# A change to a kernel

A Trainium2 kernel in raw Bass. Each change is traced through the code before it is run; then its result is given, and at the end why.

## The inputs

From the reference program:

~~~python
D_MODEL = 1024
BATCH = 1
SEQ = 1024
DEPTH = 2
DEC_BATCH = 8
DEC_SEQ = 16
PAST_LEN = 2048
CHUNK = 64
N_MIXERS = 2
N_CONV_LAYERS = (DEPTH + 1) // 2
N_HGRN_LAYERS = DEPTH // 2
CONV_K = 31
HG_HEADS = 8
HG_DK = D_MODEL // HG_HEADS
HG_DV = D_MODEL // HG_HEADS
HG_BLOCK = 16
D_FF = 2816
FFN_K = 3
EPS = 1e-6
kernel_name = 'hybrid_conformer_hgrn2_stream_step'
_drawn_inputs = setup_inputs
def setup_inputs(seed: int = 0) -> dict:
    key = jax.random.key(seed)
    ks = iter(jax.random.split(key, 32))
    def nrm(shape, scale):
        return jax.random.normal(next(ks), shape, jnp.float32) * scale
    D, F = D_MODEL, D_FF
    NC, NH = N_CONV_LAYERS, N_HGRN_LAYERS
    return {
        'x_prompt': nrm((BATCH, SEQ, D), 1.0),
        'x_sample': nrm((DEC_BATCH, DEC_SEQ, D), 1.0),
        'cache_conv': nrm((NC, DEC_BATCH, CONV_K - 1, D), 0.5),
        'state_hgrn': nrm((NH, DEC_BATCH, HG_HEADS, HG_DK, HG_DV), 0.5),
        'cache_ffn': nrm((DEPTH, DEC_BATCH, FFN_K - 1, 2 * F), 1.0),
        'norm_mix_w': 1.0 + nrm((DEPTH, D), 0.02),
        'norm_ffn_w': 1.0 + nrm((DEPTH, D), 0.02),
        'norm_final_w': 1.0 + nrm((D,), 0.02),
        'cv_w_pw1': nrm((NC, D, 2 * D), D ** -0.5),
        'cv_b_pw1': nrm((NC, 2 * D), 0.02),
        'cv_w_dw': nrm((NC, CONV_K, D), CONV_K ** -0.5),
        'cv_b_dw': nrm((NC, D), 0.02),
        'cv_ln_g': 1.0 + nrm((NC, D), 0.02),
        'cv_ln_b': nrm((NC, D), 0.02),
        'cv_w_pw2': nrm((NC, D, D), D ** -0.5),
        'cv_b_pw2': nrm((NC, D), 0.02),
        'hg_w_in': nrm((NH, D, 4 * D), D ** -0.5),
        'hg_lb_logits': nrm((NH, D), 0.5),
        'hg_norm_w': 1.0 + nrm((NH, D), 0.02),
        'hg_w_o': nrm((NH, D, D), D ** -0.5),
        'ff_w_up': nrm((DEPTH, D, 2 * F), D ** -0.5),
        'ff_b_up': nrm((DEPTH, 2 * F), 0.02),
        'ff_w_dw': nrm((DEPTH, FFN_K, 2 * F), FFN_K ** -0.5),
        'ff_b_dw': nrm((DEPTH, 2 * F), 0.02),
        'ff_w_down': nrm((DEPTH, F, D), F ** -0.5),
        'ff_b_down': nrm((DEPTH, D), 0.02),
    }
def setup_inputs(seed=0):
    import zlib
    import numpy as np
    out = dict(_drawn_inputs(seed))
    spreads = {}
    factors = {'norm_final_w': 8.2,
     'cv_ln_g': 2.974,
     'cv_ln_b': 3.327,
     'hg_norm_w': 22.359,
     'cv_b_pw2': 2.715,
     'ff_b_dw': 3.55,
     'ff_b_down': 2.781}
    for name, (base, spread) in spreads.items():
        noise = np.random.default_rng([zlib.crc32(name.encode()), seed]).standard_normal(out[name].shape)
        drawn = base * np.exp(spread * noise) if base else spread * noise
        out[name] = __import__('jax').numpy.asarray(drawn.astype(out[name].dtype))
    for name, factor in factors.items():
        out[name] = (out[name] * factor).astype(out[name].dtype)
    return out
~~~

## The kernel

This version passes the check below. Parts that the changes do not touch are left out, as marked.

~~~python
from contextlib import ExitStack
import concourse.bass as bass
from concourse import mybir
ALU = mybir.AluOpType
ACT = mybir.ActivationFunctionType
F32 = mybir.dt.float32
F32R = mybir.dt.float32r
U8 = mybir.dt.uint8
P = 128
D = 1024
SEQ = 1024
NB, NS = 8, 16
T = SEQ + NB * NS
KD = D // P
CONV_K = 31
PE_TAPS = 9
HIST = CONV_K - 1
FF = 2816
FT = FF // P
FGROUPS = FT // 2
HEADS = 8
EPS = 1e-6
NCH = 3
CW = T // NCH
LAST_PROMPT = SEQ - 2 * CW
# ... lines 26 to 31 stand in the diff
U_PW2 = U_PW1 + 2 * KD
U_F0 = U_PW2 + KD
U_HG = U_F0 + FFN_UNITS
U_WO = U_HG + HG_BIGS
U_F1 = U_WO + KD
UNITS = U_F1 + FFN_UNITS
T_PW1 = 0
T_LN = T_PW1 + 3 * KD
T_PW2 = T_LN + 2
T_F0 = T_PW2 + KD
T_HG = T_F0 + FFN_TILES
T_F1 = T_HG + KD
TILES = T_F1 + FFN_TILES
M_N0, M_F0, M_HG = 0, 3, 6
M_F1 = M_HG + 3
M_FIN = M_F1 + 3
P_N0, P_LN, P_F0, P_HG, P_WO, P_F1 = (KD * n for n in range(6))
Q_N0, Q_F0, Q_HG, Q_F1, Q_FIN = (KD * n for n in range(5))
(C_MIX0, C_MIX1, C_FFN0, C_FFN1, C_FIN, C_BA, C_BG, C_BDW, C_LNG, C_LNB, C_BPW2, C_BD0, C_BD1,
# ... lines 51 to 63 left out
STORED, W_OF_HEAD0, W_STEP = {("F", 0): U_HG, ("Q", 0): U_HG + 1}, U_HG + 8, 5
for _h in range(HEADS):
    STORED["V", _h] = U_HG + (2 if _h == 0 else 5 * _h + 1)
    STORED["G", _h] = STORED["V", _h] + 1
    if _h:
        STORED["F", _h], STORED["Q", _h] = U_HG + 5 * _h - 1, U_HG + 5 * _h
# ... lines 70 to 84 left out
def raw_count(u):
    twice = len([v for v in range(U_WO, min(u, U_F1 - 1) + 1) if v % 2 == u % 2])
    return 16 * (u // 2 + 1 + twice)
class Count:
    def __init__(self, sem):
        self.sem, self.n, self.i, self.per = sem, 0, 0, 0
# ... lines 91 to 96 left out
        self.i, self.per, self.start = i, per, self.n
    def leave(self, times):
        assert self.n - self.start == self.per, (self.n - self.start, self.per)
        self.n = self.start + self.per * times
        self.i = self.per = 0
def build(nc, d_w, d_x, d_par, d_taps, d_ffp, d_fhist, d_chist, d_state, d_const, d_mask,
          o_y, o_convp, o_convs, o_hgp, o_hgs, o_ffn):
    with ExitStack() as ctx:
        def sb(name, shape, dt=F32):
            return ctx.enter_context(nc.sbuf_tensor(name, shape, dt))
        def sem(name):
            return ctx.enter_context(nc.semaphore(name))
        X = sb("X", [P, KD, T])
        XH = sb("XH", [P, KD, T], F32R)
        XL = sb("XL", [P, KD, T], F32R)
        WRAW = sb("WRAW", [P, 2, 1024])
        WH = sb("WH", [P, 2, 1024], F32R)
        WL = sb("WL", [P, 2, 1024], F32R)
        RSTD = sb("RSTD", [P, T])
        PAR = sb("PAR", [P, NPAR, KD])
        CONST = sb("CONST", [P, 2 * P + NB])
        IDENT = CONST[:, 0:P]
        ONES = CONST[:, P:2 * P]
        ROWM = CONST[:, 2 * P:2 * P + NB]
        SMALL = sb("SMALL", [P, 2 + 2 * KD + TCH])
        EPSC = SMALL[:, 0:1]
        LB = SMALL[:, 1:1 + KD]
# ... lines 124 to 131 stand in the diff
        GL = sb("GL", [P, 2, T], F32R)
        at = [0]
        def cut(*shape, of=None):
            n = 1
            for s in shape:
                n *= s
            of, size = (ARENA, ARENA_F) if of is None else (of, ARENA_F + 4 * T)
            v = of[:, at[0]:at[0] + n]
            at[0] += n
            assert at[0] <= size, at[0]
# ... lines 142 to 147 left out
        DIAG = cut(PE_TAPS, P)
        at[0] = 0
        EXT = 2 + SEQ + NB * (2 + NS)
        CE = EXT - 2
        SQ = cut(2, T)
        ACC = cut(T)
        at[0] = 0
        U = cut(2, EXT)
        C = cut(2, EXT)
        GT = cut(T)
        FHIST = cut(2 * FT, 2 * NB)
        UOUT = cut(2 * FT, 2 + 2 * NB)
# ... lines 160 to 165 stand in the diff
        FG = cut(T, of=HGA)
        TOT = cut(T, of=HGA)
        GATE = cut(T, of=HGA)
        VF_FLAT = cut(T, of=HGA)
        VF = VF_FLAT.rearrange("p (c t) -> p c t", c=TCH)
        VT = cut(TCH, P, of=HGA)
# ... lines 172 to 178 left out
        XKEPT = nc.dram_tensor("x_kept", [KD, P, T], F32, kind="Internal").ap()
# ... lines 180 to 189 left out
        def small(what):
            p = small_place(what)
            return FLAT[:, SMALL_AT[p]:SMALL_AT[p] + (SEQ if p else T)]
# ... lines 193 to 198 left out
        raw_ld = [sem("raw_ld0"), sem("raw_ld1")]
        w_hi = sem("w_hi")
        w_split = sem("w_split")
        ps_full = sem("ps_full")
# ... lines 203 to 205 left out
        x_in = [sem(f"x_in{m}") for m in range(KD)]
# ... lines 207 to 211 left out
        state_in, state_out = sem("state_in"), sem("state_out")
        mask_in = sem("mask_in")
        outs = sem("outs")
        eps_rdy = sem("eps_rdy")
        lb_in, lb_exp = sem("lb_in"), sem("lb_exp")
        dv = sem("dv")
# ... lines 218 to 223 stand in the diff
        glu_done = sem("glu_done")
        diag_rdy = sem("diag_rdy")
        yc_rdy = sem("yc_rdy")
        ysq_rdy = sem("ysq_rdy")
        ysq_used = sem("ysq_used")
        yn_rdy = sem("yn_rdy")
# ... lines 230 to 233 left out
        g_rdy = sem("g_rdy")
        g_hi = sem("g_hi")
# ... lines 236 to 250 left out
        def full(eng, n, i=0, per=0):
            eng.wait_ge(ps_full, lin(i, per, n + 1))
# ... lines 253 to 259 left out
            eng.wait_ge(a_full, big_no(what, h) + 1)
        def emptied_big(eng, what, h):
            eng.wait_ge(a_free, big_no(what, h) + 1)
        def unit_tile(u):
            def ffn(x, t0):
# ... lines 265 to 272 stand in the diff
                return T_PW2 + u - U_PW2
            if u < U_HG:
                return ffn(u - U_F0, T_F0)
            if u < U_F1:
                assert u >= U_WO, u
                return T_HG + u - U_WO
            return ffn(u - U_F1, T_F1)
        block = ctx.enter_context(nc.Block())
        @block.sync
        def _(sp):
            def load(u, s):
                sp.dma_start(WRAW[:, s, :], d_w[u]).then_inc(raw_ld[s], 16)
            sp.dma_start(X[:, 0, :], d_x[0]).then_inc(x_in[0], 16)
            load(0, 0)
            for m in range(1, KD):
                sp.dma_start(X[:, m, :], d_x[m]).then_inc(x_in[m], 16)
            load(1, 1)
            def stretch(first, last):
                with sp.Fori(first // 2, last // 2) as i:
                    for s in range(2):
# ... lines 293 to 299 stand in the diff
                sp.dma_start(WRAW[:, u % 2, :], d_w[STORED[big]]).then_inc(raw_ld[u % 2], 16)
            for m in range(KD):
                u, cols = U_WO + m, slice(m * P, (m + 1) * P)
                sp.wait_ge(w_split, u - 1)
                of_heads = WRAW[:, u % 2, :].rearrange("p (h c) -> p h c", h=HEADS)
                sp.dma_start(of_heads[:, 0:HEADS - 1, :],
# ... lines 306 to 312 stand in the diff
                s = u % 2
                pool.wait_ge(raw_ld[s], lin(i, 8 * per, raw_count(u)))
                if U_HG <= u - 2 < U_WO:
                    pool.wait_ge(a_full, u - 2 - U_HG + 1)
                elif used is None and u >= 2:
                    used = (unit_tile(u - 2) + 1, 0)
                if used is not None:
                    pool.wait_ge(ps_full, lin(i, used[1], used[0]))
                one = WRAW[:, s, 0:1]
                nc.gpsimd.tensor_tensor(PAD, one, one, ALU.mult)
                nc.gpsimd.tensor_copy(WH[:, s, :], WRAW[:, s, :]).then_inc(w_hi, 1)
                pool.wait_ge(w_hi, lin(i, per, u + 1))
                nc.gpsimd.tensor_tensor(WL[:, s, :], WRAW[:, s, :], WH[:, s, :].bitcast(F32),
                                        ALU.subtract).then_inc(w_split, 1)
# ... lines 327 to 329 left out
            def square(q0, m):
# ... lines 331 to 333 left out
                else:
                    pool.wait_ge(sq_add, q0 + m)
                    nc.gpsimd.tensor_tensor(ACC, ACC, SQ[:, m % 2, :], ALU.add).then_inc(sq_add, 1)
            def loop(first, times, u, per_u, per_t):
                with pool.Fori(first, times) as i:
                    for k in range(per_u):
                        v = u + k + per_u * first
                        before = unit_tile(v - 2) + 1 - per_t * first
                        assert unit_tile(v - 2 + per_u) + 1 - per_t * (first + 1) == before
                        split(u + k, i, per_u, (before, per_t))
            def ffn(u0):
                for u in range(u0 + 2, u0 + 7):
                    split(u)
                loop(1, FGROUPS - 1, u0 + 1, 6, 12)
                for u in range(u0 + 1 + 6 * (FGROUPS - 1), u0 + FFN_UNITS):
                    split(u)
# ... lines 350 to 355 left out
            for u in range(U_PW2 - 2, U_PW2):
                split(u)
            split(U_PW2)
            split(U_PW2 + 1)
            for m in range(KD - 1):
                split(U_PW2 + 2 + m)
                square(Q_F0, m)
            square(Q_F0, KD - 1)
            split(U_F0 + 1)
            ffn(U_F0)
            split(U_HG)
            squares(Q_HG)
            split(U_HG + 1)
            for u in range(U_HG + 2, U_F1):
                split(u)
            split(U_F1)
            squares(Q_F1)
            split(U_F1 + 1)
            ffn(U_F1)
            squares(Q_FIN)
        @block.tensor
        def _(pe):
# ... lines 378 to 384 stand in the diff
                        pe.wait_ge(x_lo, lows + k + 1)
                    for q, (w, x) in enumerate(((wh, xh), (wh, xl), (wl, xh))):
# ... lines 387 to 400 stand in the diff
                    if m0 + c >= 2:
                        pe.wait_ge(mb_free, m0 + c - 1)
# ... lines 403 to 409 stand in the diff
                        if m % 4 == 0:
                            pe.wait_ge(w_split, lin(j, per_u, v + 1))
                        free_slot(n + m, j, per_n)
# ... lines 413 to 429 stand in the diff
            big(T_PW1 + 1, U_PW1 + 1)
            def taps(c, i=0, per=0):
                n = pw1_tile("C", c)
                glu = GLU[:, bass.ds(lin(i, per, c), 1), :].rearrange("p a t -> p (a t)")
                glu_str = glu[:, HIST + SEQ:].rearrange("p (b s) -> p b s", b=NB)
# ... lines 435 to 438 left out
                for k in range(PE_TAPS):
                    diag, first, last = DIAG[:, k, :], k == 0, k == PE_TAPS - 1
                    for q in range(2):
                        nc.tensor.matmul(two[:, q, :], diag, glu[:, k + q * CW:k + (q + 1) * CW],
                                         start=first, stop=last)
                    nc.tensor.matmul(rest, diag, glu[:, k + 2 * CW:k + SEQ], start=first, stop=last)
# ... lines 445 to 447 left out
                ins.then_inc(ps_full, 1)
            def convolved(c, i=0, per=0):
                big(pw1_tile("G", c + 1), U_PW1 + 2 * c + 2, i, 3 * per, 2 * per)
                taps(c, i, per)
                big(pw1_tile("V", c + 1), U_PW1 + 2 * c + 3, i, 3 * per, 2 * per)
            with pe.Fori(0, (KD - 2) // 2) as i:
# ... lines 454 to 463 left out
            ins.then_inc(ps_full, 1)
            free_slot(T_LN + 1)
            for k in range(KD):
                pe.wait_ge(ysq_rdy, k + 1)
                for c in range(NCH):
                    ins = nc.tensor.matmul(ps_bank(T_LN + 1, c), ONES, SQ[:, k % 2, third(c)],
# ... lines 470 to 476 stand in the diff
                s = (U_HG + a) % 2
                if k0 == 0:
                    pe.wait_ge(w_split, U_HG + a + 1)
                    if a:
                        pe.wait_ge(a_free, a)
                    else:
                        emptied(pe, T_HG - 2)
                for k in range(k0, k1):
                    if lows is not None:
                        pe.wait_ge(x_lo, lows + k + 1)
# ... lines 487 to 494 left out
            def take(what, h):
# ... lines 496 to 500 left out
                else:
                    emptied(pe, T_HG - 1)
# ... lines 503 to 564 left out
            part("F", 0, 0, KD, lows=P_HG)
# ... lines 566 to 655 left out
            def projected(m, k0, k1):
                u = U_WO + m
                s = u % 2
                if k0 == 0:
                    pe.wait_ge(w_split, u + 1)
# ... lines 661 to 665 left out
                    else:
                        free_slot(T_HG + m)
                for k in range(k0, k1):
                    if m == 0:
                        pe.wait_ge(x_lo, P_WO + k + 1)
                    wh, wl = WH[:, s, k * P:(k + 1) * P], WL[:, s, k * P:(k + 1) * P]
                    for q, (w, x) in enumerate(((wh, XH), (wh, XL), (wl, XH))):
                        for c in range(NCH):
# ... lines 674 to 679 stand in the diff
            sums(HEADS - 1)
            projected(0, 2, 4)
            spread(HEADS - 1)
            projected(0, 4, KD)
            for m in range(1, KD):
                projected(m, 0, KD)
            ffn(T_F1, U_F1, M_F1, Q_F1, P_F1, FT)
            stats(M_FIN, Q_FIN)
        @block.scalar
        def _(act):
            A = nc.scalar.activation
            ac = Count(av)
            def split_x(q0, p0, gain, source, late=None):
                def high(m):
# ... lines 694 to 708 stand in the diff
                    A(RSTD[:, third(c)], MB[:, (m0 + c) % 2, 0:CW], ACT.Sqrt, bias=EPSC, scale=1.0 / D
                      ).then_inc(mb_free, 1)
            act.dma_start(PAR[:], d_par).then_inc(const_in, 16)
            act.dma_start(CONST[:], d_const).then_inc(const_in, 16)
            act.dma_start(TAPS, d_taps).then_inc(hist_in, 16)
            act.wait_ge(lb_in, 1)
            A(OMLB, LB, ACT.Exp).then_inc(lb_exp, 1)
            act.wait_ge(eps_rdy, 1)
            split_x(Q_N0, P_N0, C_MIX0, lambda m: act.wait_ge(x_in[m], 16))
# ... lines 718 to 721 left out
            def diagonals(c, i=0, per=0):
                if per or c:
                    full(act, pw1_tile("C", c - 1), i, 3 * per)
                for k in range(PE_TAPS):
                    ins = A(DIAG[:, k, :], IDENT, ACT.Identity,
                            scale=TAPS[:, k, bass.ds(lin(i, per, c), 1)])
                ins.then_inc(diag_rdy, 1)
            def sigmoid(c, i=0, per=0):
# ... lines 730 to 732 left out
                A(xc, xc, ACT.Sigmoid, bias=PAR[:, C_BG, cc]).then_inc(glu_sig, 1)
# ... lines 734 to 742 left out
            with act.Fori(0, (KD - 2) // 2) as i:
# ... lines 744 to 754 left out
            full(act, T_LN)
            A(pieces(RSTD[:]), ps(T_LN), ACT.Copy, scale=1.0 / D).then_inc(ps_free[T_LN % 2], 1)
            for k in range(KD):
# ... lines 758 to 760 left out
                A(SQ[:, k % 2, :], X[:, k, :], ACT.Square).then_inc(ysq_rdy, 1)
            full(act, T_LN + 1)
            A(pieces(RSTD[:]), ps(T_LN + 1), ACT.Sqrt, bias=EPSC, scale=1.0 / D
              ).then_inc(ps_free[(T_LN + 1) % 2], 1)
            for k in range(KD):
                act.wait_ge(yn_rdy, k + 1)
                ac.inc(A(X[:, k, :], X[:, k, :], ACT.Silu, bias=PAR[:, C_LNB, k:k + 1],
                         scale=PAR[:, C_LNG, k:k + 1]))
                act.wait_ge(av, ac.now())
                A(XH[:, k, :], X[:, k, :], ACT.Copy).then_inc(x_hi, 1)
            for m in range(KD):
                act.wait_ge(x_lo, P_LN + m + 1)
                act.dma_start(X[:, m, :], d_x[m]).then_inc(x_in[m], 16)
            def x_final(t):
                return lambda m: emptied(act, t - KD + m)
            def ffn(layer, t0, m0, q0, p0, gain, g0, late=None):
                x_final(t0)(0)
                act.dma_start(FHIST, d_fhist[layer]).then_inc(fpar_in, 16)
                act.dma_start(FFP, d_ffp[layer]).then_inc(fpar_in, 16)
                split_x(q0, p0, gain, x_final(t0), late)
                rms(m0)
                act.wait_ge(tab_rdy, layer + 1)
                def tap(n, slot, half, i, per_n, per_s, gates, per_g):
                    emptied(act, n, i, per_n)
                    act.wait_ge(g_rdy, lin(i, per_g, gates)) if per_g or gates else None
                    at = bass.ds(lin(i, per_s, slot), 1) if per_s else slice(slot, slot + 1)
                    A(C[:, half, 0:CE], U[:, half, 2:EXT], ACT.Identity, bias=CB[:, at],
                      scale=FFP[:, at, FW2:FW2 + 1].rearrange("p a b -> p (a b)")).then_inc(tap_done, 1)
                    bias = FFP[:, at, FBU:FBU + 1].rearrange("p a b -> p (a b)")
                    A(UOUT[:, at, 0:2].rearrange("p a b -> p (a b)"), U[:, half, SEQ:SEQ + 2], ACT.Identity, bias=bias)
                    ac.inc(A(UOUT[:, at, 2:].rearrange("p a (b s) -> p (a b) s", b=NB),
                             U[:, half, 2 + SEQ:].rearrange("p (b s) -> p b s", b=NB)[:, :, NS:NS + 2],
                             ACT.Identity, bias=bias))
                def silu(f, i, per):
                    act.wait_ge(ca_done, lin(i, per, f + 1))
                    A(C[:, 0, 0:CE], C[:, 0, 0:CE], ACT.Silu).then_inc(silu_done, 1)
                def high(f, i, per, done, per_t):
# ... lines 798 to 818 stand in the diff
                with act.Fori(0, FGROUPS - 1) as j:
                    ac.enter(j, 4)
                    group(j, False)
                    ac.leave(FGROUPS - 1)
# ... lines 823 to 829 stand in the diff
            split_x(Q_HG, P_HG, C_MIX1, x_kept)
            rms(M_HG)
            act.wait_ge(ffn_out, 16)
            act.dma_start(VM, d_mask).then_inc(mask_in, 16)
            def load_state(h):
# ... lines 835 to 837 left out
            def sigmoid_f(h):
                emptied_big(act, "F", h)
                A(FG, FG, ACT.Sigmoid).then_inc(f_sig, 1)
            def tokens(what, h, dst):
                full_small(act, what, h)
                A(flat(dst), small(what), ACT.Copy).then_inc(s_free[small_place(what)], 1)
            def root(h):
                full_small(act, "SUM", h)
                A(R9, small("SUM")[:, 0:TCH], ACT.Sqrt, bias=EPSC, scale=1.0 / P
                  ).then_inc(s_free[small_place("SUM")], 1)
            def gate_of(h):
                emptied_big(act, "G", h)
                A(GATE, GATE, ACT.Silu).then_inc(gate_silu, 1)
# ... lines 851 to 855 left out
            def output_of(h):
                full_small(act, "O", h)
                A(flat(OSQ), small("O"), ACT.Square).then_inc(osq_rdy, 1)
                if h == 0:
                    act.wait_ge(kept, 16 * KD)
                A(X[:, h, :], small("O"), ACT.Copy).then_inc(s_free[small_place("O")], 1)
            def output_high(k):
                act.wait_ge(o_rdy, k + 1)
                A(XH[:, k, :], X[:, k, :], ACT.Copy).then_inc(x_hi, 1)
# ... lines 865 to 885 left out
            for k in range(HEADS - 3, HEADS - 1):
                output_high(k)
            root(HEADS - 1)
            output_high(HEADS - 1)
            for m in range(KD):
# ... lines 891 to 897 stand in the diff
                act.wait_ge(y_rdy, m + 1)
                act.dma_start(o_y[m], X[:, m, :]).then_inc(outs, 16)
            act.wait_ge(outs, 16 * KD)
            act.wait_ge(ffn_out, 32)
        @block.vector
        def _(dve):
            V = nc.vector
            dc = Count(dv)
            def mine():
                dve.wait_ge(dv, dc.now())
# ... lines 908 to 911 left out
            dc.inc(V.reciprocal(LB, OMLB))
            mine()
            dc.inc(V.tensor_tensor(OMLB, OMLB, LB, ALU.mult))
            mine()
            dc.inc(V.tensor_tensor(LB, OMLB, OMLB, ALU.subtract))
            mine()
            dc.inc(V.tensor_scalar(OMLB, LB, -1.0, 1.0, ALU.mult, ALU.add))
            def low(p0, gain, m):
                dve.wait_ge(x_hi, p0 + m + 1)
                V.scalar_tensor_tensor(out=XL[:, m, :], in0=X[:, m, :], scalar=PAR[:, gain, m:m + 1],
                                       in1=XH[:, m, :].bitcast(F32), op0=ALU.mult, op1=ALU.subtract
                                       ).then_inc(x_lo, 1)
            def rstd(m0):
                for c in range(NCH):
                    dve.wait_ge(mb_free, m0 + c + 1)
                    dc.inc(V.reciprocal(RSTD[:, third(c)], RSTD[:, third(c)]))
# ... lines 928 to 931 left out
            def scaled_apart(n, prompt, streams):
# ... lines 933 to 936 left out
                V.tensor_tensor(streams, ps_streams(n), RSTD[:, SEQ:T].rearrange("p (b s) -> p b s", b=NB),
                                ALU.mult).then_inc(ps_free[n % 2], 1)
            for m in range(KD):
                low(P_N0, C_MIX0, m)
            rstd(M_N0)
            dc.inc(V.memset(GLU[:, :, 0:HIST], 0.0))
            dve.wait_ge(hist_in, 16 * (KD + 1))
            def glu_parts(c, i, per):
# ... lines 945 to 947 left out
                return (cc, xc, xc[:, SEQ:T].rearrange("p (b s) -> p b s", b=NB), glu,
                        glu[:, HIST + SEQ:].rearrange("p (b s) -> p b s", b=NB))
            def gate_in(c, i=0, per=0):
                n = pw1_tile("G", c)
                full(dve, n, i, 3 * per)
                scaled(n, glu_parts(c, i, per)[1])
            def glu_of(c, i=0, per=0):
                cc, xc, x_str, glu, g_str = glu_parts(c, i, per)
                g_new, n = glu[:, HIST:HIST + SEQ], pw1_tile("V", c)
                full(dve, n, i, 3 * per)
# ... lines 958 to 961 left out
                V.scalar_tensor_tensor(out=g_new, in0=g_new, scalar=bias, in1=xc[:, 0:SEQ],
                                       op0=ALU.add, op1=ALU.mult)
                V.scalar_tensor_tensor(out=g_str[:, :, HIST:], in0=g_str[:, :, HIST:], scalar=bias,
                                       in1=x_str, op0=ALU.add, op1=ALU.mult).then_inc(glu_done, 1)
            def convolve(c, i=0, per=0):
                cc, xc, x_str, glu, g_str = glu_parts(c, i, per)
                dve.wait_ge(glu_done, lin(i, per, c + 1))
                for k in range(PE_TAPS, CONV_K):
# ... lines 970 to 972 left out
                    for dst, src in ((xc[:, 0:SEQ], glu[:, k:k + SEQ]), (x_str, g_str[:, :, k:k + NS])):
                        if k == PE_TAPS:
                            dc.inc(V.tensor_scalar(dst, src, w, PAR[:, C_BDW, cc], ALU.mult, ALU.add))
                        else:
                            dve.wait_ge(dv, dc.now() - 1)
                            dc.inc(V.scalar_tensor_tensor(out=dst, in0=src, scalar=w, in1=dst,
                                                          op0=ALU.mult, op1=ALU.add))
                n = pw1_tile("C", c)
                full(dve, n, i, 3 * per)
                mine()
                V.tensor_tensor(pieces(xc), ps(n), pieces(xc), ALU.add).then_inc(ps_free[n % 2], 1)
            gate_in(0)
            glu_of(0)
            with dve.Fori(0, (KD - 2) // 2) as i:
                dc.enter(i, 2 * 2 * (CONV_K - PE_TAPS))
# ... lines 988 to 990 left out
                dc.leave((KD - 2) // 2)
# ... lines 992 to 998 left out
            dc.inc(V.reciprocal(RSTD[:], RSTD[:]))
            mine()
            for k in range(KD + 1):
                if k < KD:
                    V.tensor_tensor(X[:, k, :], X[:, k, :], RSTD[:], ALU.mult).then_inc(yn_rdy, 1)
                if k >= 1:
                    dve.wait_ge(x_hi, P_LN + k)
                    V.tensor_tensor(XL[:, k - 1, :], X[:, k - 1, :], XH[:, k - 1, :].bitcast(F32),
                                    ALU.subtract).then_inc(x_lo, 1)
            def add(n, m, bias=None, i=0, per=0):
                full(dve, n, i, per)
                if bias is None:
                    ins = V.tensor_tensor(pieces(X[:, m, :]), ps(n), pieces(X[:, m, :]), ALU.add)
                else:
# ... lines 1013 to 1022 stand in the diff
                def col(k):
                    return FFP[:, :, k:k + 1].rearrange("p a b -> p (a b)")
                dc.inc(V.tensor_tensor(CB, col(FW0), col(FW1), ALU.add))
                mine()
                dc.inc(V.tensor_tensor(CB, CB, col(FW2), ALU.add))
                mine()
                dc.inc(V.tensor_tensor(CB, CB, col(FBU), ALU.mult))
                mine()
                dc.inc(V.tensor_tensor(CB, CB, col(FBD), ALU.add))
                dc.inc(V.tensor_scalar(NEGB, col(FBU), -1.0, None, ALU.mult))
                V.tensor_tensor(FHIST, FHIST, FFP[:, :, FBU:FBU + 1].broadcast_to([P, 2 * FT, 2 * NB]),
# ... lines 1034 to 1036 left out
                def up(n, slot, half, i, per_n, per_s, taps, per_t, between=(None, None)):
                    at = bass.ds(lin(i, per_s, slot), 1) if per_s else slice(slot, slot + 1)
                    u = U[:, half, :]
                    us = u[:, 2 + SEQ:].rearrange("p (b s) -> p b s", b=NB)
                    if last_up[half] is not None:
                        v, pv = last_up[half]
                        dve.wait_ge(av, lin(i, pv, v))
                    full(dve, n, i, per_n)
                    V.tensor_copy(u[:, 0:2], NEGB[:, at].broadcast_to([P, 2]))
                    V.tensor_copy(us[:, :, 0:2], FHIST[:, at, :].rearrange("p a (b s) -> p (a b) s", b=NB))
                    scaled_apart(n, u[:, 2:2 + SEQ], us[:, :, 2:])
                    if between[0]:
                        between[0]()
                    dve.wait_ge(tap_done, lin(i, per_t, taps + 1))
                    c = C[:, half, 0:CE]
                    def tap(k):
                        return V.scalar_tensor_tensor(out=c, in0=u[:, k:k + CE], scalar=FFP[:, at, k:k + 1]
                                                      .rearrange("p a b -> p (a b)"),
                                                      in1=c, op0=ALU.mult, op1=ALU.add)
                    dc.inc(tap(FW1))
                    if between[1]:
                        between[1]()
                    mine()
                    if half == 0:
# ... lines 1061 to 1067 stand in the diff
                    def streams(half):
# ... lines 1069 to 1082 stand in the diff
                        n, s, g, pn, pslot, pg = t0, 0, g0, 12, 4, 2
                    last_up[0], last_up[1] = (a0 + s + 1, pslot), None if not (s or pslot) else (a0 + s, pslot)
                    up(n + 1, s + 1, 1, j, pn, pslot, a0 + s + 1, pslot)
                    gate(g, j, pg)
                    up(n + 2, s + 2, 0, j, pn, pslot, a0 + s + 2, pslot)
                    last_up[0], last_up[1] = (a0 + s + 3, pslot), (a0 + s + 2, pslot)
                    up(n + 3, s + 3, 1, j, pn, pslot, a0 + s + 3, pslot)
                    gate(g + 1, j, pg)
                    if not last:
                        up(n + 4, s + 4, 0, j, pn, pslot, a0 + s + 4, pslot,
# ... lines 1093 to 1103 stand in the diff
                        low(*hand_over, m - 1)
                if hand_over:
                    low(*hand_over, KD - 1)
            ffn(0, T_F0, M_F0, 0, C_BD0, (P_HG, C_MIX1))
            tot, at = {}, 0
            for l in range(1, LEVELS):
                tot[l] = (at, (T if l < STREAM_LEVELS else SEQ) >> l)
                at += tot[l][1]
# ... lines 1112 to 1121 left out
            def forget(h):
                dve.wait_ge(f_sig, h + 1)
                dc.inc(V.tensor_scalar(FG, FG, OMLB[:, h:h + 1], LB[:, h:h + 1], ALU.mult, ALU.add))
            def key(h):
                mine()
                V.tensor_scalar(KRS[h % 2], FG, -1.0, 1.0, ALU.mult, ALU.add).then_inc(kq, 1)
            def totals():
                for l in range(1, LEVELS):
# ... lines 1130 to 1133 left out
                    dc.inc(V.tensor_tensor(TOT[:, a:a + w], b[:, :, 0], b[:, :, 1], ALU.mult))
# ... lines 1135 to 1147 left out
            def decayed(l, h):
                full_small(dve, f"L{l}", h)
                dve.wait_ge(kq, h * (LEVELS + 1) + l + 1)
                w, m = (T if l < STREAM_LEVELS else SEQ), 1 << (l - 1)
# ... lines 1152 to 1156 left out
                dc.inc(V.tensor_tensor(kr[:, :, 0, :], kr[:, :, 0, :],
# ... lines 1158 to 1161 left out
            def diagonals(h):
                emptied_small(dve, "SUM", h)
                dc.inc(V.reciprocal(R9, R9))
# ... lines 1165 to 1183 left out
            def states(h):
                full_small(dve, "DS", h)
                a, w = tot[LEVELS - 1]
                for c in range(PCH):
                    if c == 0:
                        ins = V.tensor_copy(ST[:, 0, :], chunk("DS", 0))
                    else:
                        mine()
                        ins = V.scalar_tensor_tensor(out=ST[:, c, :], in0=ST[:, c - 1, :],
                                                     scalar=TOT[:, a + c:a + c + 1], in1=chunk("DS", c),
                                                     op0=ALU.mult, op1=ALU.add)
                    if c < PCH - 1:
                        dc.inc(ins)
                ins.then_inc(s_free[small_place("DS")], 1)
            def stream_states(h):
# ... lines 1199 to 1202 left out
                dc.inc(V.tensor_tensor(VM, SIN, decay.broadcast_to([P, NB, P]), ALU.mult))
                mine()
                vm = VM.rearrange("p b v -> p (b v)")
                V.tensor_tensor(vm, vm, small("NS"), ALU.add).then_inc(s_free[small_place("NS")], 1)
# ... lines 1207 to 1213 left out
            dc.inc(V.memset(SC, 0.0))
            dc.inc(V.tensor_copy(MASK, VM))
# ... lines 1216 to 1255 left out
                    projected("Q", h + 1, QFS[(h + 1) % 2])
            for k in range(HEADS - 3):
                output_low(k)
            diagonals(HEADS - 1)
            for k in range(HEADS - 3, HEADS - 1):
# ... lines 1261 to 1270 stand in the diff
            for m in range(KD):
                V.scalar_tensor_tensor(out=X[:, m, :], in0=X[:, m, :], scalar=PAR[:, C_FIN, m:m + 1],
                                       in1=RSTD[:], op0=ALU.mult, op1=ALU.mult).then_inc(y_rdy, 1)
def kernel(x_prompt, x_sample, cache_conv, state_hgrn, cache_ffn,
           norm_mix_w, norm_ffn_w, norm_final_w,
# ... lines 1276 to 1294 left out
    def ffn_units(layer):
        up = units(arr(ff_w_up)[layer])
        down = tiles(arr(ff_w_down)[layer])
        out = [up[0]]
        for j in range(FGROUPS):
            out += [up[FT + 2 * j], up[2 * j + 1], up[FT + 2 * j + 1]]
            if j < FGROUPS - 1:
                out.append(up[2 * j + 2])
            two = down[:, :, 2 * j:2 * j + 2, :]
# ... lines 1304 to 1316 left out
    assert len(stream) == UNITS
    x = np.concatenate([arr(x_prompt)[0], arr(x_sample).reshape(NB * NS, D)])
    x = x.T.reshape(KD, P, T)
# ... lines 1320 to 1324 left out
    order = np.arange(2 * FT).reshape(2, FT).T.reshape(-1)
# ... lines 1326 to 1339 left out
    ins = {"w": np.stack(stream), "x": x, "par": par, "taps": taps, "ffp": ffp, "fhist": fhist, "chist": chist,
           "state": state, "const": const.astype(np.float32), "mask": mask.astype(np.float32)}
# ... lines 1342 to 1345 left out
    outs = {"y": [KD, P, T], "convp": [P, KD, HIST], "convs": [KD, P, NB, HIST], "hgp": [HEADS, P, P],
            "hgs": [HEADS, P, NB, P], "ffn": [2, P, 2 * FT, 2 + 2 * NB]}
# ... lines 1348 to 1351 left out
    y = r["out_y"].reshape(D, T).T
# ... lines 1353 to 1360 left out
~~~

## The check

Each version is built for the chip and then run in the instruction-level simulator with its race detector on. The run must end, and the outputs must be finite and agree with the reference within bounds. A version can fail by a data race, a semaphore race, a deadlock, NaN or inf, wrong values, a read of memory that it has not written, or a refusal by the build. The simulator fills memory that was never written with NaN and refuses most reads of bytes that still belong to an earlier tile.

## Change 1, to the kernel above

~~~diff
--- before.py
+++ after.py
@@ -26,6 +26,8 @@
 TCH = T // P
 PCH = SEQ // P
 FFN_UNITS = 2 * FT + FT
+FFN_TAIL = 6 * (FGROUPS - 2) + 5
+FFN_STORED = [*range(FFN_TAIL), *(FFN_TAIL + x for x in (2, 3, 4, 0, 1, 5, 6))]
 FFN_TILES = 2 * FT + FGROUPS * KD
 HG_BIGS = 4 * HEADS
 U_PW1 = 0
@@ -124,8 +126,11 @@
         OMLB = SMALL[:, 1 + KD:1 + 2 * KD]
         R9 = SMALL[:, 1 + 2 * KD:1 + 2 * KD + TCH]
         PAD = SMALL[:, 1 + 2 * KD + TCH:]
-        ARENA_F = 13056
+        ARENA_F, FFN_F = 13056, 8448
         with nc.sbuf_tensor("HGA", [P, ARENA_F + 4 * T], F32) as HGA:
+            pass
+        with nc.sbuf_tensor("FFN_ARENA", [P, FFN_F], F32), \
+                nc.sbuf_tensor("GH2", [P, 2, T], F32R) as GH2, nc.sbuf_tensor("GL2", [P, 2, T], F32R) as GL2:
             pass
         ARENA = sb("ARENA", [P, ARENA_F])
         GH = sb("GH", [P, 2, T], F32R)
@@ -160,6 +165,7 @@
         FFP = cut(2 * FT, 5)
         NEGB = cut(2 * FT)
         CB = cut(2 * FT)
+        assert at[0] <= FFN_F and FFN_F + 4 * T <= ARENA_F, at[0]
         at[0] = 0
         QFS = [cut(T, of=HGA) for _ in range(2)]
         KRS = [cut(T, of=HGA) for _ in range(2)]
@@ -218,6 +224,7 @@
         av = sem("av")
         x_hi = sem("x_hi")
         x_lo = sem("x_lo")
+        x_used = sem("x_used")
         sq_rdy = sem("sq_rdy")
         sq_add = sem("sq_add")
         glu_sig = sem("glu_sig")
@@ -265,8 +272,10 @@
                 if x == 0:
                     return t0
                 j, k = divmod(x - 1, 6)
-                ups = 3 if j == FGROUPS - 1 else 4
-                return t0 + 1 + 12 * j + (k if k < ups else ups + 3 + 4 * (k - ups))
+                if x >= FFN_TAIL:
+                    t, k = t0 + 1 + 12 * (FGROUPS - 2) + 4, x - FFN_TAIL
+                    return t + (k if k < 3 else 3 + 3 + 4 * (k - 3))
+                return t0 + 1 + 12 * j + (k if k < 4 else 4 + 3 + 4 * (k - 4))
             if u < U_PW2:
                 return pw1_tile("GV"[u % 2], u // 2)
             if u < U_F0:
@@ -293,7 +302,12 @@
                         sp.wait_ge(w_split, i * 2 + (s - 1))
                         sp.dma_start(WRAW[:, s, :], d_w[bass.ds(i * 2 + s, 1), :, :].rearrange("a p c -> (a p) c")
                                      ).then_inc(raw_ld[s], 16)
-            stretch(2, U_HG)
+            def ffn_end(u0):
+                for x in range(FFN_TAIL - 1, FFN_UNITS):
+                    sp.wait_ge(w_split, u0 + x - 1)
+                    sp.dma_start(WRAW[:, (u0 + x) % 2, :], d_w[u0 + FFN_STORED[x]]).then_inc(raw_ld[(u0 + x) % 2], 16)
+            stretch(2, U_F0 + FFN_TAIL - 1)
+            ffn_end(U_F0)
             for a, big in enumerate(BIGS):
                 u = U_HG + a
                 sp.wait_ge(w_split, u - 1)
@@ -306,7 +320,8 @@
                              d_w[W_OF_HEAD0:W_OF_HEAD0 + W_STEP * (HEADS - 2) + 1:W_STEP, :, cols]
                              .rearrange("h p c -> p h c")).then_inc(raw_ld[u % 2], 16)
                 sp.dma_start(of_heads[:, HEADS - 1, :], d_w[U_F1 - 1, :, cols]).then_inc(raw_ld[u % 2], 16)
-            stretch(U_F1, UNITS)
+            stretch(U_F1, U_F1 + FFN_TAIL - 1)
+            ffn_end(U_F1)
         @block.gpsimd
         def _(pool):
             def split(u, i=0, per=0, used=None):
@@ -378,7 +393,7 @@
             def free_slot(n, i=0, per=0):
                 if per or n >= 2:
                     pe.wait_ge(ps_free[n % 2], lin(i, per // 2, n // 2))
-            def product(n, parts, lows=None):
+            def product(n, parts, lows=None, hand_over=False):
                 last = len(parts) - 1
                 for k, (wh, wl, xh, xl) in enumerate(parts):
                     if lows is not None:
@@ -387,14 +402,16 @@
                         for c in range(NCH):
                             ins = nc.tensor.matmul(ps_bank(n, c), w, x[:, third(c)],
                                                    start=(k == 0 and q == 0), stop=(k == last and q == 2))
+                    if hand_over and k < last:
+                        ins.then_inc(x_used, 1)
                 return ins
-            def big(n, u, i=0, per_n=0, per_u=0, lows=None):
+            def big(n, u, i=0, per_n=0, per_u=0, lows=None, hand_over=False):
                 pe.wait_ge(w_split, lin(i, per_u, u + 1))
                 free_slot(n, i, per_n)
                 s = u % 2
                 parts = [(WH[:, s, k * P:(k + 1) * P], WL[:, s, k * P:(k + 1) * P],
                           XH[:, k, :], XL[:, k, :]) for k in range(KD)]
-                product(n, parts, lows).then_inc(ps_full, 1)
+                product(n, parts, lows, hand_over).then_inc(ps_full, 1)
             def stats(m0, q0):
                 pe.wait_ge(sq_add, q0 + KD)
                 for c in range(NCH):
@@ -403,7 +420,7 @@
                     nc.tensor.matmul(MB[:, (m0 + c) % 2, 0:CW], ONES, ACC[:, third(c)],
                                      start=True, stop=True).then_inc(mb_full, 1)
             def ffn(t0, u0, m0, q0, p0, g0):
-                def down(n, u, j, per_n, per_u, gates, per_g):
+                def down(n, u, j, per_n, per_u, gates, per_g, gh=GH, gl=GL):
                     pe.wait_ge(g_lo, lin(j, per_g, gates))
                     for m in range(KD):
                         v = u + m // 4
@@ -413,17 +430,18 @@
                         a = (m % 4) * 2 * P
                         product(n + m, [(WH[:, v % 2, a + k * P:a + (k + 1) * P],
                                          WL[:, v % 2, a + k * P:a + (k + 1) * P],
-                                         GH[:, k, :], GL[:, k, :]) for k in range(2)]).then_inc(ps_full, 1)
+                                         gh[:, k, :], gl[:, k, :]) for k in range(2)]).then_inc(ps_full, 1)
                 big(t0, u0, lows=p0)
                 stats(m0, q0)
-                with pe.Fori(0, FGROUPS - 1) as j:
+                with pe.Fori(0, FGROUPS - 2) as j:
                     for k in range(4):
                         big(t0 + 1 + k, u0 + 1 + k, j, 12, 6)
                     down(t0 + 5, u0 + 5, j, 12, 6, g0 + 2, 2)
-                n, u = t0 + 12 * (FGROUPS - 1), u0 + 6 * (FGROUPS - 1)
-                for k in range(3):
+                n, u = t0 + 12 * (FGROUPS - 2), u0 + 6 * (FGROUPS - 2)
+                for k in range(7):
                     big(n + 1 + k, u + 1 + k)
-                down(n + 4, u + 4, 0, 0, 0, g0 + FT, 0)
+                down(n + 8, u + 8, 0, 0, 0, g0 + FT - 2, 0)
+                down(n + 16, u + 10, 0, 0, 0, g0 + FT, 0, GH2, GL2)
             pe.wait_ge(const_in, 32)
             big(T_PW1, U_PW1, lows=P_N0)
             stats(M_N0, Q_N0)
@@ -470,7 +488,7 @@
                                            start=(k == 0), stop=(k == KD - 1))
                 ins.then_inc(ysq_used if k < KD - 1 else ps_full, 1)
             for m in range(KD):
-                big(T_PW2 + m, U_PW2 + m, lows=P_LN if m == 0 else None)
+                big(T_PW2 + m, U_PW2 + m, lows=P_LN if m == 0 else None, hand_over=m == KD - 1)
             ffn(T_F0, U_F0, M_F0, Q_F0, P_F0, 0)
             def part(what, h, k0, k1, lows=None):
                 a = big_no(what, h)
@@ -674,6 +692,8 @@
                             ins = nc.tensor.matmul(ps_bank(T_HG + m, c), w, x[:, k, third(c)],
                                                    start=(k == 0 and q == 0), stop=(k == KD - 1 and q == 2),
                                                    skip_group_check=True)
+                    if m == KD - 1 and k < KD - 1:
+                        ins.then_inc(x_used, 1)
                 if k1 == KD:
                     ins.then_inc(ps_full, 1)
             projected(0, 0, 2)
@@ -694,15 +714,17 @@
                     A(XH[:, m, :], X[:, m, :], ACT.Identity, scale=PAR[:, gain, m:m + 1]).then_inc(x_hi, 1)
                 for m in range(KD):
                     source(m)
+                    if late is not None and m == KD - 1:
+                        for k in range(KD - 1):
+                            act.wait_ge(x_used, late + k + 1)
+                            high(k)
                     if p0 is not None and late is None:
                         high(m)
                     if q0 + m >= 2:
                         act.wait_ge(sq_add, q0 + m - 1)
                     A(SQ[:, m % 2, :], X[:, m, :], ACT.Square).then_inc(sq_rdy, 1)
                 if late is not None:
-                    full(act, late)
-                    for m in range(KD):
-                        high(m)
+                    high(KD - 1)
             def rms(m0):
                 for c in range(NCH):
                     act.wait_ge(mb_full, m0 + c + 1)
@@ -798,21 +820,24 @@
                     act.wait_ge(g_rdy, lin(i, per, f + 1))
                     act.wait_ge(ps_full, lin(i, per_t, done))
                     A(GH[:, (f - g0) % 2, :], GT, ACT.Copy).then_inc(g_hi, 1)
+                def high_last(f):
+                    act.wait_ge(g_rdy, f + 1)
+                    A(GH2[:, (f - g0) % 2, :], GT, ACT.Copy).then_inc(g_hi, 1)
                 f0 = layer * FT
                 tap(t0, 0, 0, 0, 0, 0, g0, 0)
                 silu(f0, 0, 0)
                 def group(j, last):
                     if last:
-                        n, s, g, f = t0 + 12 * j, 4 * j, g0 + 2 * j, f0 + 2 * j
+                        n, s, g, f = t0 + 12 * (j - 1) + 4, 4 * j, g0 + 2 * j, f0 + 2 * j
                         j, pn, pslot, pf = 0, 0, 0, 0
                     else:
                         n, s, g, f, pn, pslot, pf = t0, 0, g0, f0, 12, 4, 2
                     tap(n + 1, s + 1, 1, j, pn, pslot, g, pf)
-                    high(g, j, pf, n + 1, pn)
+                    high_last(g) if last else high(g, j, pf, n + 1, pn)
                     tap(n + 2, s + 2, 0, j, pn, pslot, g + 1, pf)
                     silu(f + 1, j, pf)
                     tap(n + 3, s + 3, 1, j, pn, pslot, g + 1, pf)
-                    high(g + 1, j, pf, n + 1, pn)
+                    high_last(g + 1) if last else high(g + 1, j, pf, n + 1, pn)
                     if not last:
                         tap(n + 4, s + 4, 0, j, pn, pslot, g + 2, pf)
                         silu(f + 2, j, pf)
@@ -823,7 +848,7 @@
                 group(FGROUPS - 1, True)
                 act.wait_ge(av, ac.now())
                 act.dma_start(o_ffn[layer], UOUT).then_inc(ffn_out, 16)
-            ffn(0, T_F0, M_F0, Q_F0, P_F0, C_FFN0, 0, late=T_F0 - 1)
+            ffn(0, T_F0, M_F0, Q_F0, P_F0, C_FFN0, 0, late=0)
             def x_kept(m):
                 x_final(T_HG)(m)
                 act.dma_start(XKEPT[m], X[:, m, :]).then_inc(kept, 16)
@@ -891,7 +916,7 @@
                 act.wait_ge(x_lo, P_WO + m + 1)
                 act.dma_start(X[:, m, :], XKEPT[m]).then_inc(x_in[m], 16)
             act.wait_ge(state_out, 32 * HEADS)
-            ffn(1, T_F1, M_F1, Q_F1, P_F1, C_FFN1, FT, late=T_F1 - 1)
+            ffn(1, T_F1, M_F1, Q_F1, P_F1, C_FFN1, FT, late=KD - 1)
             split_x(Q_FIN, None, None, x_final(TILES))
             rms(M_FIN)
             for m in range(KD):
@@ -1013,10 +1038,14 @@
                     ins = V.scalar_tensor_tensor(out=pieces(X[:, m, :]), in0=ps(n), scalar=PAR[:, bias, m:m + 1],
                                                  in1=pieces(X[:, m, :]), op0=ALU.add, op1=ALU.add)
                 ins.then_inc(ps_free[n % 2], 1)
-            for m in range(KD):
+            for m in range(KD - 1):
                 dve.wait_ge(x_in[m], 32)
                 add(T_PW2 + m, m, C_BPW2)
-            for m in range(KD):
+            for m in range(KD - 2):
+                low(P_F0, C_FFN0, m)
+            dve.wait_ge(x_in[KD - 1], 32)
+            add(T_PW2 + KD - 1, KD - 1, C_BPW2)
+            for m in range(KD - 2, KD):
                 low(P_F0, C_FFN0, m)
             def ffn(layer, t0, m0, g0, bias, hand_over):
                 dve.wait_ge(fpar_in, 32 * (layer + 1))
@@ -1061,7 +1090,7 @@
                         tap(FW0).then_inc(ca_done, 1)
                     else:
                         dc.inc(tap(FW0))
-                def gate(f, i, per):
+                def gate(f, i, per, gh=GH, gl=GL, between=None):
                     dve.wait_ge(silu_done, lin(i, per, f - g0 + layer * FT + 1))
                     mine()
                     V.tensor_tensor(GT[:, 0:SEQ], C[:, 0, 0:SEQ], C[:, 1, 0:SEQ], ALU.mult)
@@ -1069,14 +1098,17 @@
                         return C[:, half, 2 + SEQ:EXT].rearrange("p (b s) -> p b s", b=NB)[:, :, 0:NS]
                     V.tensor_tensor(GT[:, SEQ:T].rearrange("p (b s) -> p b s", b=NB), streams(0), streams(1),
                                     ALU.mult).then_inc(g_rdy, 1)
+                    if between:
+                        between()
                     dve.wait_ge(g_hi, lin(i, per, f + 1))
-                    V.tensor_tensor(GL[:, (f - g0) % 2, :], GT, GH[:, (f - g0) % 2, :].bitcast(F32),
+                    V.tensor_tensor(gl[:, (f - g0) % 2, :], GT, gh[:, (f - g0) % 2, :].bitcast(F32),
                                     ALU.subtract).then_inc(g_lo, 1)
                 a0 = layer * 2 * FT
                 last_up = [None, None]
                 up(t0, 0, 0, 0, 0, 0, a0, 0)
                 def group(j, last):
                     if last:
+                        j = FGROUPS - 2
                         n, s, g = t0 + 12 * j, 4 * j, g0 + 2 * j
                         j, pn, pslot, pg = 0, 0, 0, 0
                     else:
@@ -1093,11 +1125,22 @@
                            [lambda m=m: add(n + 5 + m, m, None, j, pn) for m in range(2)])
                         for m in range(2, KD):
                             add(n + 5 + m, m, None, j, pn)
-                with dve.Fori(0, FGROUPS - 1) as j:
+                    else:
+                        up(n + 4, s + 4, 0, 0, 0, 0, a0 + s + 4, 0)
+                        last_up[0], last_up[1] = (a0 + s + 5, 0), (a0 + s + 4, 0)
+                        up(n + 5, s + 5, 1, 0, 0, 0, a0 + s + 5, 0)
+                        gate(g + 2, 0, 0, GH2, GL2)
+                        up(n + 6, s + 6, 0, 0, 0, 0, a0 + s + 6, 0)
+                        last_up[0], last_up[1] = (a0 + s + 7, 0), (a0 + s + 6, 0)
+                        up(n + 7, s + 7, 1, 0, 0, 0, a0 + s + 7, 0, [None, lambda: add(n + 8, 0)])
+                        gate(g + 3, 0, 0, GH2, GL2, lambda: add(n + 9, 1))
+                        for m in range(2, KD):
+                            add(n + 8 + m, m)
+                with dve.Fori(0, FGROUPS - 2) as j:
                     dc.enter(j, 6)
                     group(j, False)
-                    dc.leave(FGROUPS - 1)
-                group(FGROUPS - 1, True)
+                    dc.leave(FGROUPS - 2)
+                group(FGROUPS - 2, True)
                 for m in range(KD):
                     add(t0 + FFN_TILES - KD + m, m, bias)
                     if hand_over and m:
@@ -1261,10 +1304,14 @@
                 output_low(k)
             gated(HEADS - 1)
             output_low(HEADS - 1)
-            for m in range(KD):
+            for m in range(KD - 1):
                 dve.wait_ge(x_in[m], 48)
                 add(T_HG + m, m)
-            for m in range(KD):
+            for m in range(KD - 2):
+                low(P_F1, C_FFN1, m)
+            dve.wait_ge(x_in[KD - 1], 48)
+            add(T_HG + KD - 1, KD - 1)
+            for m in range(KD - 2, KD):
                 low(P_F1, C_FFN1, m)
             ffn(1, T_F1, M_F1, FT, C_BD1, None)
             rstd(M_FIN)
~~~

### Trace

1. The hunks in order:
 - Constants: `FFN_TAIL`, `FFN_STORED`, a new unit order in the last groups.
 - Memory: `FFN_ARENA`, `GH2`, `GL2`, laid under `ARENA`; an assert on the FFN cuts.
 - Semaphore `x_used`.
 - `unit_tile`: tiles of units from `FFN_TAIL` on.
 - sync: two shorter `stretch` calls, plus `ffn_end`, on `WRAW` and `raw_ld`.
 - tensor: `hand_over` in `product`/`big`, `down` with `gh, gl`, loop of 9 trips, tail of 7 ups and two downs, `x_used` increments in the last `T_PW2` tile and in `projected`.
 - scalar: `split_x` with `late` now an `x_used` base; `high_last` into `GH2`; last group renumbered.
 - vector: adds and lows before each FFN reordered; `gate` with `gh, gl, between`; a longer last group; loop of 9 trips.

2. Unit order. FT=22, FGROUPS=11, so `FFN_UNITS`=66 and `FFN_TAIL`=6*9+5=59. In `ffn_units`, group 9 stores ups at 55..58 and downs at 59, 60; group 10 stores ups at 61..63 and downs at 64, 65. `FFN_STORED[59..65]` = 61, 62, 63, 59, 60, 64, 65, which is three ups, the downs of group 9, then the downs of group 10. PE with u=u0+54 uses ups u0+55..61, downs u0+62, 63 and u0+64, 65. The orders agree.

3. Tiles. With n=t0+108, PE makes ups n+1..n+7, downs n+8..n+15 and n+16..n+23; n+23 = t0+131, and `FFN_TILES`=44+88=132. `unit_tile`: x=59..61 give t0+113..115 = n+5..n+7. x=62 gives t0+119 = n+11, the fourth tile of that down; x=63 gives n+15, 64 gives n+19, 65 gives n+23. Pool's `loop(1, FGROUPS - 1, u0 + 1, 6, 12)` splits u0+7..u0+60 and looks back only to x=58, which is still on the linear formula. Its two-trip assert holds, and the straight splits u0+61..65 use the new values.

4. Loads. `U_F0`=24, so `stretch(2, 82)` covers units 2..81 and `ffn_end` covers x=58..65, units 82..89; `U_HG`=90. The second covers 130..187, then 188..195; `UNITS`=196. Each still waits `w_split` at u-1 and increments the slot of its parity. The per-slot counts match `raw_count`.

5. Memory. FFN cuts: 2340+2340+1152+704+792+220+44+44 = 7636 floats, under 8448; 8448+4608 = 13056 = `ARENA_F`. `GH2` and `GL2` therefore lie at floats 8448..13056 of `ARENA`, above every FFN cut, given the same release-and-reallocate scheme as `HGA`. Total SBUF does not grow. Does anything of the convolution still hold those floats? Its output transfers and the cuts before `DIAG` are left out, so this cannot be settled; the write of `GH2` comes at the end of the FFN.

6. The tail of the FFN. DVE empties n+1..n+7, with `add(n + 8, 0)` inside `up(n + 7)`, `add(n + 9, 1)` inside the last gate, then n+10..n+15 and n+16..n+23. PE's n+10 needs n+8 freed, and n+11 needs n+9 freed; both adds come without waiting on those PE tiles. The first down waits `g_lo` at g0+20, given by gates done before `up(n + 4)`. ACT's last group has n=t0+112, taps t0+113..115, slots 41..43, matching DVE. `high_last` needs only `g_rdy`, since `GH2` has no earlier reader in that FFN. No cycle here.

7. Is `U` overwritten before ACT has read it? DVE's `up(n + 6)` follows `gate(g + 2)`, whose `g_hi` comes from an ACT instruction issued after tap n+4. ScalarE is strict FIFO, as the Trainium skill's PSUM page states, so the reads of that half precede. `up(n + 7)` is covered likewise: ACT's tap n+5 precedes `high_last(g)`.

8. `x_used` counts. `big(T_PW2 + 7, ..., hand_over)` increments after k=0..6: values 1..7. `projected(7, 0, KD)` raises it to 8..14. ACT waits `late + k + 1`: 1..7 with late=0, 8..14 with late=7. Matmuls complete in program order (the Trainium skill's TensorE page), so `XH[:, k]` and `XL[:, k]` are free of all earlier matmuls' reads at each value. The counts are right.

9. Does the new hand-over order still close between ACT and DVE? `T_F0` = 24+2+8 = 34. ACT in `split_x`, for m=0..6, runs `source(m)` = `emptied(act, 26 + m)`, then a square. At m=7 the first statement is `source(m)`, that is `emptied(act, 33)`; only after it come
 `act.wait_ge(x_used, late + k + 1)` and `high(k)`.
 So no `high` of this split is issued until tile 33 has been emptied. For layer 0 the `if p0 is not None and late is None` branch is skipped, so there is no other `high` before `source(7)`.

10. Who empties tile 33? Only DVE's `add(T_PW2 + KD - 1, KD - 1, C_BPW2)`. DVE now runs adds for m=0..6 (tiles 26..32), then
 `for m in range(KD - 2): low(P_F0, C_FFN0, m)`, and only then `dve.wait_ge(x_in[KD - 1], 32)` and the add of tile 33.
 `low(P_F0, C_FFN0, 0)` begins with `dve.wait_ge(x_hi, p0 + m + 1)` = 17, since P_F0=16. `x_hi` stands at 16 after the eight highs of `P_N0` and the eight of `P_LN`. The 17th increment is `high(0)` of this split.

11. Could `emptied(act, 33)` be met earlier? Its body is left out, but its uses fix its meaning: `tap` calls it before reading the `U` that the evacuation of tile n wrote, and `free_slot` waits `n // 2` for tile n-2. It must therefore require the evacuation of tile n itself: 17 odd tiles on `ps_free[1]`, for 1..33. Tile 35 cannot stand in, since it lies behind tile 34, whose `big(t0, u0, lows=p0)` waits for `x_lo`, which DVE has not given.

12. The cycle: ACT at `source(7)` waits for DVE's add of tile 33; DVE at `low(.., 0)` waits for ACT's `high(0)`; each is behind the other in its own stream. PE finishes tile 33 and then stops at `x_lo` 17. Pool stops for want of the eighth square or of a used weight slot. Nothing frees ACT or DVE. The same shape recurs before layer 1 with tiles `T_HG`..`T_F1 - 1`, but is never reached.

13. Ranking: the unseen convolution transfers of step 5 are only a possible concern and lie later. The ACT/DVE cycle is certain on every schedule and comes first, after the convolution layer's last projection. The forecast is a hang.

Verdict before the run: it deadlocks (chance of passing: 3 in 100).

### Result

The version deadlocked.

~~~text
DeadlockException: Deadlock detected!
simulate(): machine quiescent with 46 timeline(s) still parked — deadlock:
  core 0 I-10498: parked on SemWait { wait: SyncWait { sync_type: semaphore, id: 106, ant_name: Some("ps_free1"), wait_mode: sem_ge_imm, wait_value: Some(17), wait_reg: None }, receive_overhead_ns: 4 }
  core 0 I-12899: parked on SemWait { wait: SyncWait { sync_type: semaphore, id: 131, ant_name: Some("x_hi"), wait_mode: sem_ge_imm, wait_value: Some(17), wait_reg: None }, receive_overhead_ns: 7 }
  core 0 I-14710: parked on SemWait { wait: SyncWait { sync_type: semaphore, id: 103, ant_name: Some("w_split"), wait_mode: sem_ge_reg, wait_value: None, wait_reg: Some("SP_tmp_67") }, receive_overhead_ns: 0 }
  core 0 I-2938: parked on SemWait { wait: SyncWait { sync_type: semaphore, id: 132, ant_name: Some("x_lo"), wait_mode: sem_ge_imm, wait_value: Some(17), wait_reg: None }, receive_overhead_ns: 29 }
[cut]
~~~

## Trying a fix

Steps 9 to 12 found it: `ps_free1` at 17 is `source(7)`'s wait for tile 33, `x_hi` at 17 is DVE's `low(P_F0, C_FFN0, 0)`, `x_lo` at 17 is PE's. The message is cut. A repair must issue the seven early highs before `source(7)`, for both layers.

~~~diff
--- before.py
+++ after.py
@@ -714,9 +714,9 @@
                     A(XH[:, m, :], X[:, m, :], ACT.Identity, scale=PAR[:, gain, m:m + 1]).then_inc(x_hi, 1)
                 for m in range(KD):
-                    source(m)
                     if late is not None and m == KD - 1:
                         for k in range(KD - 1):
                             act.wait_ge(x_used, late + k + 1)
                             high(k)
+                    source(m)
                     if p0 is not None and late is None:
                         high(m)
~~~

The highs of k=0..6 need only X columns whose sources were already awaited and `x_used`, which PE raises once tile 31 is emptied and its weights are split. They bring `x_hi` to 23, so DVE finishes its six lows and empties tile 33; `high(7)` then brings 24. Layer 1 closes likewise. The counts do not change. The remaining risk is what the deadlock hid: `GH2` and `GL2` over convolution floats whose transfers are in left-out lines. Chance of passing: 80 in 100.

The patched version passed the check.

The pass confirms that with `source(m)` below the seven highs both layers' hand-overs close, and that the check finds no race in the layout and order which the deadlock had hidden. It does not show a run on a chip, which was not made. The patch cures the fault: it adds no wait and gives up no part of the change. Both FFN calls share `split_x`, so no second place needs mending. The word "must" before the patch is too strong: putting VectorE's eighth add back ahead of its first `low`, before both layers, would also break the cycle, but it would take back that part of the change.

## Why change 1 failed

The rule comes from the code: each stream reaches a wait only after the waits before it, so work that another stream needs must not stand behind a wait which that stream's later work satisfies. Before the change VectorE made all eight adds before its first `low`, so no add stood behind a `high`, and `source(7)` could safely come first. These are semaphore waits, so a chip would hang too (not run).

The trace in hindsight. Steps 9 to 12 decided it, and they hold. Step 11 inferred the left-out body of `emptied`; the parked wait on `ps_free1` confirms its count of 17. Step 5 left open whether earlier convolution transfers still use the floats of `GH2`. The deadlock did not settle that; the patched version keeps that layout and passed the simulator's race detector.

To carry over. When one engine's work is moved ahead of an add that frees a tile, check that the engine supplying that work does not first wait for the same tile to be freed.
